# A change to a kernel

A Trainium2 kernel in raw Bass. Each change is traced through the code before it is run; then its result is given, and at the end why.

## The inputs

From the reference program:

~~~python
D_MODEL = 2048
BATCH = 1
SEQ = 256
DEPTH = 2
MIX_WIDTH = D_MODEL
HEAD_DIM = 128
ATTN_WIDTH = MIX_WIDTH // 2
N_HEADS = ATTN_WIDTH // HEAD_DIM
POOL_WIDTH = MIX_WIDTH - ATTN_WIDTH
POOL_WINDOWS = (2, 4, 8, 16)
N_POOL_GROUPS = len(POOL_WINDOWS)
POOL_GROUP = POOL_WIDTH // N_POOL_GROUPS
IN_WIDTH = 3 * ATTN_WIDTH + POOL_WIDTH
DILATED_CONFIGS = ((128, 1), (512, 4), (2048, 16))
Q_BLOCK = 64
ROPE_DIM = HEAD_DIM // 4
ROPE_THETA = 500000.0
D_FF = 4 * D_MODEL
EPS = 1e-6
NEG_BIG = -1e30
kernel_name = "hybrid_dilated_attn_multiscale_pool_encoder"
_drawn_inputs = setup_inputs
def setup_inputs(seed: int = 0) -> dict:
    key = jax.random.key(seed)
    ks = jax.random.split(key, 16)
    f32 = jnp.float32
    def gain(k, n):
        return 1.0 + 0.05 * jax.random.normal(k, (DEPTH, n), f32)
    x = jax.random.normal(ks[0], (BATCH, SEQ, D_MODEL), f32)
    positions = jnp.broadcast_to(jnp.arange(SEQ, dtype=jnp.int32), (BATCH, SEQ))
    return {
        "x": x,
        "positions": positions,
        "g_mix_pre": gain(ks[1], D_MODEL),
        "w_in": jax.random.normal(ks[2], (DEPTH, D_MODEL, IN_WIDTH), f32) * D_MODEL ** -0.5,
        "g_attn_out": gain(ks[3], ATTN_WIDTH),
        "w_pool": jax.random.normal(ks[4], (DEPTH, N_POOL_GROUPS, POOL_GROUP, POOL_GROUP), f32) * POOL_GROUP ** -0.5,
        "pool_scale": 1.0 + 0.1 * jax.random.normal(ks[5], (DEPTH, POOL_WIDTH), f32),
        "g_pool_out": gain(ks[6], POOL_WIDTH),
        "w_out": jax.random.normal(ks[7], (DEPTH, MIX_WIDTH, D_MODEL), f32) * MIX_WIDTH ** -0.5,
        "g_mix_post": gain(ks[8], D_MODEL),
        "g_ffn_pre": gain(ks[9], D_MODEL),
        "w_up": jax.random.normal(ks[10], (DEPTH, D_MODEL, D_FF), f32) * D_MODEL ** -0.5,
        "w_down": jax.random.normal(ks[11], (DEPTH, D_FF, D_MODEL), f32) * D_FF ** -0.5,
        "g_ffn_post": gain(ks[12], D_MODEL),
    }
def setup_inputs(seed=0):
    import zlib
    import numpy as np
    out = dict(_drawn_inputs(seed))
    spreads = {}
    factors = {}
    for name, (base, spread) in spreads.items():
        noise = np.random.default_rng([zlib.crc32(name.encode()), seed]).standard_normal(out[name].shape)
        drawn = base * np.exp(spread * noise) if base else spread * noise
        out[name] = __import__('jax').numpy.asarray(drawn.astype(out[name].dtype))
    for name, factor in factors.items():
        out[name] = (out[name] * factor).astype(out[name].dtype)
    return out
~~~

## The kernel

This version passes the check below. Parts that the changes do not touch are left out, as marked.

~~~python
import numpy as np
import concourse.bass as bass
from concourse import mybir
F32 = mybir.dt.float32
F32R = mybir.dt.float32r
I32 = mybir.dt.int32
ALU = mybir.AluOpType
ACT = mybir.ActivationFunctionType
AX = mybir.AxisListType
P = 128
D = 2048
SEQ = 256
DEPTH = 2
T = SEQ // P
HALF_W = D // 2
HEADS = HALF_W // 128
WINDOWS = (2, 4, 8, 16)
GROUP = HALF_W // len(WINDOWS)
D_FF = 4 * D
ROPE = 32
THETA = 500000.0
EPS = 1e-6
NEG_BIG = -1e30
CH = 512
KT = D // P
PAIRS = 4
FF_GROUPS = D_FF // D
UNITS_A = 8
CHUNKS = D // CH
HU_B1 = 2 * UNITS_A
HU_B2 = HU_B1 + CHUNKS
HU_F = HU_B2 + CHUNKS
HU_GROUP = 4 * CHUNKS
HU_LAYER = HU_F + FF_GROUPS * HU_GROUP
ACC_B1 = UNITS_A
ACC_B2 = ACC_B1 + CHUNKS
ACC_F = ACC_B2 + CHUNKS
ACC_LAYER = ACC_F + FF_GROUPS * 2 * CHUNKS
TB_Y = 4
TB_QK = 6
TB_H2 = 14
TB_F = 18
TB_LAYER = TB_F + FF_GROUPS * CHUNKS
XG_Y = 8
XG_O = 12
XG_H2 = 16
XG_LAYER = 24
SQ_Y = 8
SQ_B2 = 10
SQ_H2 = 18
SQ_F = 26
SQ_LAYER = 34
RS_X1, RS_P, RS_A, RS_POST1, RS_X2, RS_POST2 = 0, 2, 3, 4, 6, 8
RS_LAYER = 10
COL_X1, COL_P, COL_A, COL_POST1, COL_X2, COL_POST2 = 0, 2, 4, 6, 8, 10
G_MIX, G_FFN, G_ATTN, G_POOL, G_LAYER = 0, 16, 32, 40, 48
Y_ORDER = [(0, 0), (1, 0), (0, 1), (1, 1)]
def mix_order(t, c):
    return 4 * (c // 2) + 2 * t + c % 2
def ff_order(t, c):
    return 2 * c + t
BAND = P + max(WINDOWS) // 2
BAND_AT = SEQ - BAND
RING = 2 * PAIRS
RAW = PAIRS
XG_SLOTS = 2
T_INIT = 2 * CHUNKS
def trunc_bits(v, bits):
    m, e = np.frexp(v)
    return float(np.ldexp(np.trunc(np.ldexp(m, bits)), int(e) - bits))
def build(nc, x_in, positions, g_mix_pre, w_in, g_attn_out, w_pool, pool_scale, g_pool_out,
          w_out, g_mix_post, g_ffn_pre, w_up, w_down, g_ffn_post, out):
    top = [((nc.sbuf_base + 31) // 32) * 32]
    def region(nbytes):
        at = top[0]
        top[0] += (nbytes + 31) // 32 * 32
        assert top[0] <= nc.sbuf_usable_end, top[0]
        return at
    def at(name, shape, dtype, offset):
        return nc.alloc_sbuf_tensor_at(name, shape, dtype, offset=offset)
    def own(name, shape, dtype=F32):
        return at(name, shape, dtype, region(4 * int(np.prod(shape[1:]))))
    x = own("x", [P, T, D])
    raw = own("raw", [P, RAW, 2 * CH])
    w_hi = own("w_hi", [P, RING, 2 * CH], F32R)
    w_lo = own("w_lo", [P, RING, 2 * CH], F32R)
# ... lines 87 to 95 left out
    f_hi = at("f_hi", [P, KT, SEQ], F32R, r_f)
    f_lo = at("f_lo", [P, KT, SEQ], F32R, r_f + 4 * KT * SEQ)
# ... lines 98 to 119 left out
    rows_others = at("rows_others", [4 * KT, P], F32, r_f + 4 * P)
    gains_d = own("gains_d", [P, 2, DEPTH + 1, KT])
    gains_half = own("gains_half", [P, 2, DEPTH + 1, KT // 2])
    gain = own("gain", [P, G_LAYER])
    cos_t = own("cos_t", [P, T, ROPE // 2])
    sin_t = own("sin_t", [P, T, ROPE // 2])
    pos_i = own("pos_i", [P, T], I32)
    ss_x = own("ss_x", [P, T, CHUNKS])
    ss_post = own("ss_post", [P, T, CHUNKS])
    ss_p = own("ss_p", [P, T])
    mean_sq = own("mean_sq", [P, 12])
    rstd = own("rstd", [P, 12])
    neg_max = own("neg_max", [P, HEADS, T])
    den = own("den", [P, HEADS, T])
    rden = own("rden", [P, HEADS, T])
    minus_half = own("minus_half", [P, 2])
    ones = own("ones", [P, 1])
    warm = own("warm", [P, 1])
    rt = [own(f"rt{n}", [P, T, ROPE // 2]) for n in range(6)]
    rt_i = own("rt_i", [P, T, ROPE // 2], I32)
    pos_f = own("pos_f", [P, T])
    freq = own("freq", [P, ROPE // 2])
    acc_bank = [nc.alloc_psum_tensor(f"acc_bank{t}", [P, CH], F32) for t in range(T)]
    t_bank = [nc.alloc_psum_tensor(f"t_bank{n}", [P, CH], F32) for n in range(2)]
    s_bank = [nc.alloc_psum_tensor(f"s_bank{n}", [P, CH], F32) for n in range(2)]
    o_bank = nc.alloc_psum_tensor("o_bank", [P, CH], F32)
    ssa_bank = nc.alloc_psum_tensor("ssa_bank", [P, CH], F32)
    sem = nc.alloc_semaphore
    gains_loaded, others_loaded, pos_loaded = (sem("gains_loaded"), sem("others_loaded"),
                                               sem("pos_loaded"))
    ones_made, warm_done = sem("ones_made"), sem("warm_done")
# ... lines 151 to 154 left out
    stored = sem("stored")
    hi_made, lo_made, w_used = sem("hi_made"), sem("lo_made"), sem("w_used")
    acc_done = sem("acc_done")
    acc_free = [sem(f"acc_free{t}") for t in range(T)]
# ... lines 159 to 165 left out
    setup_done, gains_turned, gains_ready, gain_ready = (sem("setup_done"), sem("gains_turned"),
                                                         sem("gains_ready"), sem("gain_ready"))
    ident_made, table_step, band_ready, bias_ready = (sem("ident_made"), sem("table_step"),
                                                      sem("band_ready"), sem("bias_ready"))
    angle_ready, rope_table_ready = sem("angle_ready"), sem("rope_table_ready")
    pooled_done, pooled_ready, y_done, y_ready = (sem("pooled_done"), sem("pooled_ready"),
                                                  sem("y_done"), sem("y_ready"))
    rope_step = sem("rope_step")
    s_done, score_ready, max_ready = sem("s_done"), sem("score_ready"), sem("max_ready")
    exp_done, rden_ready, prob_ready = sem("exp_done"), sem("rden_ready"), sem("prob_ready")
    o_done, o_squared, o_summed = sem("o_done"), sem("o_squared"), sem("o_summed")
    ssa_done = sem("ssa_done")
    def h_cols(t):
        return slice(t * P, (t + 1) * P)
    def c_cols(c):
        return slice(c * CH, (c + 1) * CH)
    ld = bass.ds
    def f_out(dst, u, t):
        return dst[:, ld(u * 4, 4), h_cols(t)]
    def result_stands(eng, t, result, hu):
        if t == 0:
            eng.wait_ge(acc_done, result + 1)
        else:
            eng.wait_ge(w_used, RING + PAIRS * hu + PAIRS)
    with nc.Block() as block:
        @block.sync
        def _(sp):
            sp.dma_start(rows_mix[:, :], g_mix_pre.rearrange("l (k p) -> (l k) p", p=P)
                         ).then_inc(gains_loaded, 16)
            x_rows = x_in[0].rearrange("(t p) d -> t p d", p=P)
            sp.dma_start(x[:, 0, 0:D // 2], x_rows[0][:, 0:D // 2]).then_inc(x_loaded[0], 16)
            def load_half(w, l, row, col, hu):
                for p in range(PAIRS):
                    sp.wait_ge(lo_made, hu * PAIRS + p + 1)
                    src = w[ld(l, 1), ld(row + p * 2 * P, 2 * P), ld(col, CH)]
                    sp.dma_start(raw[:, p, :].rearrange("p (k c) -> p k c", k=2),
                                 src.rearrange("a (k p) c -> p (a k) c", p=P)
                                 ).then_inc(raw_loaded[p], 16)
            def load_unit(w, l, row, col, hu):
                load_half(w, l, row, col, hu)
                load_half(w, l, row + HALF_W, col, hu + 1)
            def load_post_row(g, l):
                src = g[ld(l, 1), :].to_broadcast([P, D])
                sp.dma_start(post_row[:, :], src).then_inc(post_row_loaded, 16)
            def load_group(l, g):
                hu = l * HU_LAYER + HU_F + g * HU_GROUP
                with sp.Fori(0, CHUNKS) as u:
                    load_unit(w_up, l, 0, g * D + u * CH, hu + u * 2)
                with sp.Fori(0, CHUNKS) as c:
                    load_unit(w_down, l, g * D, c * CH, hu + 2 * CHUNKS + c * 2)
            with sp.Fori(0, DEPTH) as l:
                hu = l * HU_LAYER
                with sp.Fori(0, 2) as u:
                    load_unit(w_in, l, 0, 3 * HALF_W + u * CH, hu + u * 2)
                sp.wait_ge(acc_done, l * ACC_LAYER + 1)
                sp.dma_start(w_pool_s[:, :, :],
                             w_pool[ld(l, 1)].rearrange("a g (c p) d -> p (a g c) d", p=P)
                             ).then_inc(pool_w_loaded, 16)
                sp.dma_start(scale_row[:, :], pool_scale[ld(l, 1), :].to_broadcast([P, HALF_W])
                             ).then_inc(scale_loaded, 16)
                with sp.Fori(0, 6) as u:
                    load_unit(w_in, l, 0, u * CH, hu + 4 + u * 2)
                sp.wait_ge(post_ready, T_INIT + l * 4 * CHUNKS)
                load_post_row(g_mix_post, l)
                with sp.Fori(0, CHUNKS) as c:
                    load_half(w_out, l, HALF_W, c * CH, hu + HU_B1 + c)
                with sp.Fori(0, CHUNKS) as c:
                    load_half(w_out, l, 0, c * CH, hu + HU_B2 + c)
                with sp.Fori(0, FF_GROUPS - 1) as g:
                    load_group(l, g)
                sp.wait_ge(post_ready, T_INIT + l * 4 * CHUNKS + 2 * CHUNKS)
                load_post_row(g_ffn_post, l)
                load_group(l, FF_GROUPS - 1)
            out_rows = out[0].rearrange("(t p) d -> t p d", p=P)
            for t in range(T):
                for c in range(CHUNKS):
                    sp.wait_ge(x_ready, 16 * DEPTH + t * CHUNKS + c + 1)
                    sp.dma_start(out_rows[t][:, c_cols(c)], x[:, t, c_cols(c)]).then_inc(stored, 16)
            sp.wait_ge(stored, 16 * T * CHUNKS)
        @block.tensor
        def _(pe):
            def pair(t, p, hu, half, hi, lo, k0, bank, first, last, result):
                slot = half * PAIRS + p
                begin, end = first and p == 0, last and p == PAIRS - 1
                if begin:
                    pe.wait_ge(acc_free[t], result + 1)
                if t == 0:
                    pe.wait_ge(lo_made, hu * PAIRS + p + 1 + RAW)
                for k in range(2):
                    kt = k0 + 2 * p + k
                    xh, xl = hi[:, kt, h_cols(t)], lo[:, kt, h_cols(t)]
                    wh = w_hi[:, slot, c_cols(k)]
                    wl = w_lo[:, slot, c_cols(k)]
                    pe.matmul(bank[:, :], xh, wh, start=begin and k == 0, stop=False)
                    pe.matmul(bank[:, :], xh, wl, start=False, stop=False)
                    mm = pe.matmul(bank[:, :], xl, wh, start=False, stop=end and k == 1)
                if t == 1:
                    mm.then_inc(w_used, 1)
                elif end:
                    mm.then_inc(acc_done, 1)
            def unit(hu, result, hi, lo, before=None):
                for n in range(4):
                    t, half = n // 2, n % 2
                    for p in range(PAIRS):
                        if before is not None:
                            before(n, p)
                        pair(t, p, hu + half, half, hi, lo, 8 * half, acc_bank[t],
                             half == 0, half == 1, result)
            def h_turns(l, h, which):
                for i in which:
                    t, c = i // CHUNKS, i % CHUNKS
                    pe.wait_ge(x_ready, l * 16 + 8 * h + i + 1)
                    if i >= 2:
                        pe.wait_ge(xg_ready, l * XG_LAYER + (0, XG_H2)[h] + i - 1)
                    for j in range(4):
                        tr = pe.transpose(t_bank[i % 2][:, h_cols(j)],
                                          x[:, t, c * CH + j * P:c * CH + (j + 1) * P],
                                          ident[:, :])
                    tr.then_inc(tb_done[i % 2], 1)
            def h_first_unit(l, h):
                def before(n, p):
                    if (n, p) == (1, 1):
                        h_turns(l, h, (4, 5))
                    if (n, p) == (2, 1):
                        h_turns(l, h, (6, 7))
                    if p % 2 == 0:
                        pe.wait_ge(st_lo, XG_SLOTS + l * XG_LAYER + (0, XG_H2)[h]
                                   + 2 * n + p // 2 + 1)
                return before
# ... lines 295 to 306 left out
            with pe.Fori(0, DEPTH) as l:
# ... lines 308 to 328 left out
                def pool_out(g):
                    pe.wait_ge(pooled_ready, l * 4 + g + 1)
                    if g < 2:
                        pe.wait_ge(pooled_ready, l * 4 + g + 3)
                    else:
                        pe.wait_ge(y_ready, l * 4 + g - 1)
                    for t in range(T):
                        for ct in range(2):
                            mm = pe.matmul(s_bank[g % 2][:, t * GROUP:(t + 1) * GROUP],
                                           pooled_t[:, 2 * g + ct, h_cols(t)],
                                           w_pool_s[:, 2 * g + ct, :], start=ct == 0, stop=ct == 1)
                    mm.then_inc(y_done, 1)
                def y_turn(i):
                    t, c = Y_ORDER[i]
                    pe.wait_ge(y_ready, l * 4 + 2 * c + 2)
                    if i >= 2:
                        pe.wait_ge(xg_ready, l * XG_LAYER + XG_Y + i - 1)
                    for j in range(4):
                        tr = pe.transpose(t_bank[i % 2][:, h_cols(j)],
                                          y[:, c, t, h_cols(j)], ident[:, :])
                    tr.then_inc(tb_done[i % 2], 1)
# ... lines 350 to 364 left out
                def scores(c):
                    for e in range(2):
                        pe.wait_ge(tb_free[e], l * 8 + 2 * c + 1)
                        if c == 0:
                            pe.wait_ge(y_ready, l * 4 + 3 + e)
                        else:
                            pe.wait_ge(score_ready, l * HEADS + 2 * c + e - 1)
                        for t in range(T):
                            mm = pe.matmul(s_bank[e][:, t * SEQ:(t + 1) * SEQ],
                                           qk_t[:, e, h_cols(t)], qk_t[:, e, SEQ:2 * SEQ],
                                           start=True, stop=True)
                        mm.then_inc(s_done, 1)
                def turn_probs(c):
                    for e in range(2):
                        pe.wait_ge(prob_ready, l * HEADS + 2 * c + e + 1)
                        pe.wait_ge(tb_free[e], l * 8 + 2 * c + 1)
                        for kt in range(T):
                            for t in range(T):
                                tr = pe.transpose(
                                    t_bank[e][:, kt * SEQ + t * P:kt * SEQ + (t + 1) * P],
                                    probs[:, e, t, h_cols(kt)], ident[:, :])
                        tr.then_inc(tb_done[e], 1)
# ... lines 387 to 418 left out
                def with_v1(n, p):
                    if (n, p) == (0, 2):
                        y_turn(0)
                        y_turn(1)
                    if (n, p) == (1, 2):
                        y_turn(2)
                        y_turn(3)
                    if (n, p) == (2, 2):
                        turn_qk(0)
                    if (n, p) == (3, 0):
                        scores(0)
# ... lines 430 to 469 left out
                def turn_f(g, u, t):
                    pe.wait_ge(f_ready, l * 32 + g * 8 + u * 2 + t + 1)
                    pe.wait_ge(flo_made, l * 32 + g * 8 + u * 2 + t + 1)
                    for j in range(4):
                        tr = pe.transpose(t_bank[t][:, h_cols(j)], act_f[:, t, h_cols(j)],
                                          ident[:, :])
                    tr.then_inc(tb_done[t], 1)
                def group(g, first, last):
                    hu = hu0 + HU_F + g * HU_GROUP
                    r = a0 + ACC_F + g * (2 * CHUNKS)
                    h_before = h_first_unit(l, 1) if first else None
                    def up_first(n, p):
                        if h_before is not None:
                            h_before(n, p)
                        if (n, p) == (3, 2):
                            turn_f(g, 0, 0)
                    unit(hu, r, h_hi, h_lo, up_first)
                    with pe.Fori(1, CHUNKS) as u:
                        def up_next(n, p):
                            if (n, p) == (1, 2):
                                turn_f(g, u - 1, 1)
                            if (n, p) == (3, 2):
                                turn_f(g, u, 0)
                        unit(hu + u * 2, r + u, h_hi, h_lo, up_next)
                    def down_first(n, p):
                        if (n, p) == (1, 2):
                            turn_f(g, CHUNKS - 1, 1)
                        if p == 0:
                            pe.wait_ge(flo_made, T + l * 32 + g * 8 + (3, 7, 4, 8)[n])
                    def down_last(n, p):
                        if (n, p) in ((2, 3), (3, 1)):
                            with pe.If(l < DEPTH - 1):
                                h_turns(l + 1, 0, (0, 1) if n == 2 else (2, 3))
                    unit(hu + 2 * CHUNKS, r + CHUNKS, f_hi, f_lo, down_first)
                    with pe.Fori(1, CHUNKS - 1 if last else CHUNKS) as c:
                        unit(hu + 2 * CHUNKS + c * 2, r + CHUNKS + c, f_hi, f_lo)
                    if last:
                        unit(hu + HU_GROUP - 2, r + 2 * CHUNKS - 1, f_hi, f_lo, down_last)
                group(0, True, False)
                with pe.Fori(1, FF_GROUPS - 1) as g:
                    group(g, False, False)
                group(FF_GROUPS - 1, False, True)
        @block.scalar
        def _(act):
            def split_hi(hu, half, which=range(PAIRS)):
                for p in which:
                    act.wait_ge(raw_loaded[p], hu * 16 + 16)
                    act.wait_ge(w_used, hu * PAIRS + p + 1)
                    act.copy(w_hi[:, half * PAIRS + p, :], raw[:, p, :]).then_inc(hi_made, 1)
            def stationary_hi(i, dst, slot, k):
                act.wait_ge(xg_ready, i + 1)
                act.copy(dst, xg[:, slot, :].rearrange("p (k n) -> p k n", k=k)).then_inc(st_hi, 1)
            def h_chunks(l, h, which):
                for i in which:
                    t, c = i // CHUNKS, i % CHUNKS
                    stationary_hi(l * XG_LAYER + (0, XG_H2)[h] + i,
                                  h_hi[:, 4 * c:4 * c + 4, h_cols(t)], i % 2, 4)
            def h_squares(l, h, t):
                for c in range(CHUNKS):
                    i = t * CHUNKS + c
                    act.wait_ge(x_ready, l * 16 + 8 * h + i + 1)
                    if h or i:
                        act.wait_ge(sq_done, l * SQ_LAYER + (0, SQ_H2)[h] + i)
                    act.activation(junk[:, :], x[:, t, c_cols(c)], ACT.Square,
                                   accum_out=ss_x[:, t, c:c + 1]).then_inc(sq_done, 1)
            def h_first_unit(l, h, hu):
                split_hi(hu + 1, 1, (1, 2, 3))
                h_squares(l, h, 0)
                h_chunks(l, h, range(4, 8))
                h_squares(l, h, 1)
            def take_proj(l, u, t):
                act.wait_ge(rstd_ready, T + l * RS_LAYER + RS_X1 + t + 1)
                result_stands(act, t, l * ACC_LAYER + u, l * HU_LAYER + u * 2 + 1)
                act.mul(proj_out(u, t), acc_bank[t][:, :], rstd[:, COL_X1 + t:COL_X1 + t + 1]
                        ).then_inc(acc_free[t], 1)
            def proj_out(u, t):
                if isinstance(u, int):
                    return proj[:, u, t, :]
                return proj[:, ld(u, 1), t, :].rearrange("p a c -> p (a c)")
            act.wait_ge(ones_made, 1)
            act.copy(warm[:, :], ones[:, :]).then_inc(warm_done, 1)
            x_rows = x_in[0].rearrange("(t p) d -> t p d", p=P)
            act.wait_ge(x_loaded[0], 16)
# ... lines 553 to 568 left out
            with act.Fori(0, DEPTH) as l:
# ... lines 570 to 588 left out
                def take_pooled(g):
                    act.wait_ge(pooled_done, l * 4 + g + 1)
                    act.copy(pooled_t[:, 2 * g:2 * g + 2, :],
                             s_bank[g % 2][:, :].rearrange("p (c n) -> p c n", c=2)
                             ).then_inc(pooled_ready, 1)
# ... lines 594 to 608 left out
                def take_qk(c):
                    for e in range(2):
                        act.wait_ge(tb_done[e], l * TB_LAYER + TB_QK + 2 * c + 1)
                        act.copy(qk_t[:, e, :], t_bank[e][:, :]).then_inc(tb_free[e], 1)
                def exponentials(c):
                    for e in range(2):
                        h = 2 * c + e
                        act.wait_ge(max_ready, l * HEADS + h + 1)
                        for t in range(T):
                            ex = act.activation(probs[:, e, t, :], probs[:, e, t, :], ACT.Exp,
                                                bias=neg_max[:, h, t:t + 1],
                                                accum_out=den[:, h, t:t + 1])
                            ex.then_inc(exp_done, 1)
# ... lines 622 to 627 left out
                def take_probs_t(c):
                    for e in range(2):
                        act.wait_ge(tb_done[e], l * TB_LAYER + TB_QK + 2 * c + 2)
                        act.copy(probs_t[:, e, :, :],
                                 t_bank[e][:, :].rearrange("p (k n) -> p k n", k=2)
                                 ).then_inc(tb_free[e], 1)
                def take_mix(t, c):
                    act.wait_ge(rstd_ready, T + l * RS_LAYER + RS_P + 1)
                    result_stands(act, t, a0 + ACC_B1 + c, hu0 + HU_B1 + c)
                    act.mul(acc[:, t, c_cols(c)], acc_bank[t][:, :],
                            rstd[:, COL_P + t:COL_P + t + 1]).then_inc(acc_free[t], 1)
# ... lines 639 to 657 left out
                def post_square(base, n, result, t, c):
                    act.wait_ge(acc_free[t], 1 + result + 1)
                    act.wait_ge(sq_done, l * SQ_LAYER + base + n)
                    act.activation(junk[:, :], acc[:, t, ld(c * CH, CH)], ACT.Square,
                                   accum_out=ss_post[:, t, ld(c, 1)]).then_inc(sq_done, 1)
                def mix_square(t, c):
                    post_square(SQ_B2, mix_order(t, c), a0 + ACC_B2 + c, t, c)
# ... lines 665 to 679 left out
                def activate(g, u, t):
                    act.wait_ge(rstd_ready, T + l * RS_LAYER + RS_X2 + t + 1)
                    result_stands(act, t, a0 + ACC_F + g * 8 + u,
                                  hu0 + HU_F + g * HU_GROUP + u * 2 + 1)
                    act.activation(act_f[:, t, :], acc_bank[t][:, :], ACT.Relu,
                                   scale=rstd[:, COL_X2 + t:COL_X2 + t + 1]
                                   ).then_inc(acc_free[t], 1)
                    act.wait_ge(acc_free[t], 1 + a0 + ACC_F + g * 8 + u + 1)
                    act.activation(act_f[:, t, :], act_f[:, t, :], ACT.Square
                                   ).then_inc(f_ready, 1)
                def f_chunk_hi(g, u, t):
                    act.wait_ge(tb_done[t], l * TB_LAYER + TB_F + g * 4 + u + 1)
                    act.copy(f_out(f_hi, u, t), t_bank[t][:, :].rearrange("p (k n) -> p k n", k=4)
                             ).then_inc(fhi_made, 1)
                def up_unit(g, u, hu):
                    activate(g, u, 0)
                    split_hi(hu + 2, 0)
                    f_chunk_hi(g, u, 0)
                    split_hi(hu + 3, 1, (0, 1, 2))
                    activate(g, u, 1)
                    split_hi(hu + 3, 1, (3,))
                    f_chunk_hi(g, u, 1)
                def group(g, first, last):
                    hu = hu0 + HU_F + g * HU_GROUP
                    if first:
                        h_first_unit(l, 1, hu)
                    with act.Fori(0, CHUNKS) as u:
                        up_unit(g, u, hu + u * 2)
                    if not last:
                        with act.Fori(0, CHUNKS) as c:
                            split_hi(hu + 8 + c * 2 + 2, 0)
                            split_hi(hu + 8 + c * 2 + 3, 1)
                        return
                    r = a0 + ACC_F + g * 8 + CHUNKS
                    with act.Fori(0, CHUNKS - 1) as c:
                        post_square(SQ_F, c * 2, r + c, 0, c)
                        split_hi(hu + 8 + c * 2 + 2, 0)
                        split_hi(hu + 8 + c * 2 + 3, 1)
                        post_square(SQ_F, c * 2 + 1, r + c, 1, c)
                    c = CHUNKS - 1
                    post_square(SQ_F, 2 * c, r + c, 0, c)
                    with act.If(l < DEPTH - 1):
                        split_hi(hu + HU_GROUP, 0)
                        h_chunks(l + 1, 0, (0, 1))
                        h_chunks(l + 1, 0, (2, 3))
                        split_hi(hu + HU_GROUP + 1, 1, (0,))
                    post_square(SQ_F, 2 * c + 1, r + c, 1, c)
                    act.wait_ge(sq_done, (l + 1) * SQ_LAYER)
                group(0, True, False)
                with act.Fori(1, FF_GROUPS - 1) as g:
                    group(g, False, False)
                group(FF_GROUPS - 1, False, True)
        @block.vector
        def _(dve):
            def split_lo(hu, half, which=range(PAIRS)):
                for p in which:
                    dve.wait_ge(hi_made, hu * PAIRS + p + 1)
                    slot = half * PAIRS + p
                    dve.tensor_tensor(w_lo[:, slot, :], raw[:, p, :],
                                      w_hi[:, slot, :].bitcast(F32), ALU.subtract
                                      ).then_inc(lo_made, 1)
            def scaled(i, slot, bank, g, k):
                dve.wait_ge(st_lo, i + 1)
                dve.tensor_tensor(
                    xg[:, slot, :].rearrange("p (k n) -> p k n", k=k),
                    bank[:, :].rearrange("p (k n) -> p k n", k=k),
                    gain[:, g:g + k, None].to_broadcast([P, k, CH // k]), ALU.mult
                    ).then_inc(xg_ready, 1)
            def mean(col, src):
                dve.tensor_scalar(src, src, 1.0 / D, EPS, ALU.mult, ALU.add,
                                  accum_out=mean_sq[:, col:col + 1]).then_inc(mean_ready, 1)
            def add_posts(l, h, which):
                for i in which:
                    t, c = i // CHUNKS, i % CHUNKS
                    col = (COL_POST2, COL_POST1)[h] + t
                    dve.wait_ge(rstd_ready, l * RS_LAYER + h * (RS_POST1 + T) + t + 1)
                    dve.wait_ge(post_ready, l * 4 * CHUNKS + h * (2 * CHUNKS)
                                + (ff_order, mix_order)[h](t, c) + 1)
                    dve.scalar_tensor_tensor(x[:, t, c_cols(c)], acc[:, t, c_cols(c)],
                                             rstd[:, col:col + 1], x[:, t, c_cols(c)],
                                             ALU.mult, ALU.add).then_inc(x_ready, 1)
            def h_chunks(l, h, which):
                for i in which:
                    dve.wait_ge(tb_done[i % 2], l * TB_LAYER + (0, TB_H2)[h] + i // 2 + 1)
                    scaled(l * XG_LAYER + (0, XG_H2)[h] + i, i % 2, t_bank[i % 2],
                           (G_MIX, G_FFN)[h] + 4 * (i % CHUNKS), 4)
            def mean_x(l, h, t):
                dve.wait_ge(sq_done, l * SQ_LAYER + (0, SQ_H2)[h] + 4 + 4 * t)
                mean((COL_X1, COL_X2)[h] + t, ss_x[:, t, :])
            def h_first_unit(l, h, hu):
                add_posts(l, h, (4, 5))
                split_lo(hu + 1, 1, (2, 3))
                mean_x(l, h, 0)
                h_chunks(l, h, (4, 5))
                add_posts(l, h, (6, 7))
                h_chunks(l, h, (6, 7))
            dve.sem_inc(lo_made, RAW)
            dve.sem_inc(flo_made, T)
            dve.memset(ones[:, :], 1.0).then_inc(ones_made, 1)
            dve.memset(rstd[:, :], 1.0).then_inc(setup_done, 1)
            dve.memset(acc[:, 1, :], 0.0).then_inc(setup_done, 1)
# ... lines 781 to 804 left out
            for n in range(2):
                src = s_bank[1][:, (2 + n) * KT:(3 + n) * KT]
                dve.tensor_copy(gains_half[:, n, 0:DEPTH, :],
                                src.rearrange("p (l k) -> p l k", l=DEPTH)).then_inc(gains_ready, 1)
            split_lo(1, 1, (0, 1))
            dve.wait_ge(gain_ready, 4)
# ... lines 811 to 813 left out
            with dve.Fori(0, DEPTH) as l:
# ... lines 815 to 844 left out
                def scale_pooled(g):
                    dve.wait_ge(y_done, l * 4 + g + 1)
                    row = scale_row[:, g * GROUP:(g + 1) * GROUP]
                    dve.tensor_tensor(y[:, g // 2, :, (g % 2) * GROUP:(g % 2 + 1) * GROUP],
                                      s_bank[g % 2][:, :].rearrange("p (t n) -> p t n", t=T),
                                      row[:, None, :].to_broadcast([P, T, GROUP]), ALU.mult
                                      ).then_inc(y_ready, 1)
# ... lines 852 to 866 left out
                dve.tensor_scalar(mean_sq[:, COL_P:COL_P + 2], ss_p[:, :], 1.0 / HALF_W, EPS,
                                  ALU.mult, ALU.add).then_inc(mean_ready, 1)
                def masked_scores(c):
                    for e in range(2):
# ... lines 871 to 874 left out
                        dve.scalar_tensor_tensor(
                            probs[:, e].rearrange("p t n -> p (t n)"), s_bank[e][:, :],
                            float(P) ** -0.5, bias[:, :, :].rearrange("p t n -> p (t n)"),
                            ALU.mult, ALU.add).then_inc(score_ready, 1)
                        dve.wait_ge(score_ready, l * HEADS + h + 1)
                        dve.tensor_reduce(neg_max[:, h, :], probs[:, e, :, :], AX.X, ALU.max,
                                          negate=True).then_inc(max_ready, 1)
                def normalised(c):
                    for e in range(2):
                        h = 2 * c + e
                        dve.wait_ge(exp_done, l * 2 * HEADS + 2 * h + 2)
                        dve.reciprocal(rden[:, h, :], den[:, h, :]).then_inc(rden_ready, 1)
                        dve.wait_ge(rden_ready, l * HEADS + h + 1)
                        dve.tensor_scalar(probs[:, e, 0, :], probs[:, e, 0, :], rden[:, h, 0:1],
                                          None, ALU.mult)
                        dve.tensor_scalar(probs[:, e, 1, :], probs[:, e, 1, :], rden[:, h, 1:2],
                                          None, ALU.mult).then_inc(prob_ready, 1)
                split_lo(hu0 + 16, 0)
                dve.wait_ge(bias_ready, 1)
# ... lines 894 to 913 left out
                def mixed(t, c):
                    result_stands(dve, t, a0 + ACC_B2 + c, hu0 + HU_B2 + c)
                    dve.scalar_tensor_tensor(acc[:, t, c_cols(c)],
                                             (acc_bank, s_bank)[c % 2][t][:, :],
                                             rstd[:, COL_A + t:COL_A + t + 1],
                                             acc[:, t, c_cols(c)], ALU.mult, ALU.add
                                             ).then_inc(acc_free[t], 1)
                def mean_post(base, n, col, t):
                    dve.wait_ge(sq_done, l * SQ_LAYER + base + n + 1)
                    mean(col + t, ss_post[:, t, :])
                dve.wait_ge(ssa_done, l + 1)
                dve.tensor_scalar(mean_sq[:, COL_A:COL_A + 2], ssa_bank[:, 0:2],
                                  1.0 / HALF_W, EPS, ALU.mult, ALU.add).then_inc(mean_ready, 1)
                dve.wait_ge(rstd_ready, T + l * RS_LAYER + RS_A + 1)
                mixed(0, 0)
# ... lines 929 to 947 left out
                def f_chunk_lo(g, u, t):
                    dve.wait_ge(fhi_made, l * 32 + g * 8 + u * 2 + t + 1)
                    dve.tensor_tensor(f_out(f_lo, u, t),
                                      t_bank[t][:, :].rearrange("p (k n) -> p k n", k=4),
                                      f_out(f_hi, u, t).bitcast(F32), ALU.subtract
                                      ).then_inc(flo_made, 1)
                def down_sum(g, c, t, first):
                    result_stands(dve, t, a0 + ACC_F + g * 8 + CHUNKS + c,
                                  hu0 + HU_F + g * HU_GROUP + 2 * CHUNKS + c * 2 + 1)
                    dst = acc[:, t, ld(c * CH, CH)]
                    if first:
                        dve.tensor_copy(dst, acc_bank[t][:, :]).then_inc(acc_free[t], 1)
                    else:
                        dve.tensor_tensor(dst, acc_bank[t][:, :], dst, ALU.add
                                          ).then_inc(acc_free[t], 1)
                def group(g, first, last):
                    hu = hu0 + HU_F + g * HU_GROUP
                    def up_unit(u, at_start):
                        split_lo(hu + u * 2 + 2, 0)
                        if at_start:
                            mean_x(l, 1, 1)
                        f_chunk_lo(g, u, 0)
                        split_lo(hu + u * 2 + 3, 1)
                        f_chunk_lo(g, u, 1)
                    if first:
                        h_first_unit(l, 1, hu)
                        up_unit(0, True)
                    with dve.Fori(1 if first else 0, CHUNKS) as u:
                        up_unit(u, False)
                    with dve.Fori(0, CHUNKS - 1 if last else CHUNKS) as c:
                        down_sum(g, c, 0, first)
                        split_lo(hu + 8 + c * 2 + 2, 0)
                        split_lo(hu + 8 + c * 2 + 3, 1)
                        down_sum(g, c, 1, first)
                    if not last:
                        return
                    c = CHUNKS - 1
                    for src, at_col in ((gains_d, G_MIX), (gains_half, G_ATTN)):
                        n = 2 * src.shape[3]
                        dve.tensor_copy(gain[:, at_col:at_col + n],
                                        src[:, :, ld(l + 1, 1), :].rearrange("p y a k -> p (y a) k")
                                        ).then_inc(gain_ready, 1)
                    down_sum(g, c, 0, first)
                    mean_post(SQ_F, ff_order(0, c), COL_POST2, 0)
                    add_posts(l + 1, 0, range(4))
                    with dve.If(l < DEPTH - 1):
                        dve.wait_ge(gain_ready, 4 + 2 * l + 2)
                        h_chunks(l + 1, 0, (0, 1))
                        split_lo(hu + HU_GROUP, 0, (0, 1, 2))
                        h_chunks(l + 1, 0, (2, 3))
                        split_lo(hu + HU_GROUP, 0, (3,))
                    down_sum(g, c, 1, first)
                    with dve.If(l < DEPTH - 1):
                        split_lo(hu + HU_GROUP + 1, 1, (0,))
                    mean_post(SQ_F, ff_order(1, c), COL_POST2, 1)
                    with dve.If(l < DEPTH - 1):
                        split_lo(hu + HU_GROUP + 1, 1, (1,))
# ... lines 1005 to 1010 left out
        def _(pool):
            def stationary_lo(i, hi, lo, slot, k):
                pool.wait_ge(st_hi, i + 1)
                pool.tensor_tensor(lo, xg[:, slot, :].rearrange("p (k n) -> p k n", k=k),
                                   hi.bitcast(F32), ALU.subtract).then_inc(st_lo, 1)
            def h_chunks(l, h, which):
                for i in which:
                    t, c = i // CHUNKS, i % CHUNKS
                    stationary_lo(l * XG_LAYER + (0, XG_H2)[h] + i,
                                  h_hi[:, 4 * c:4 * c + 4, h_cols(t)],
                                  h_lo[:, 4 * c:4 * c + 4, h_cols(t)], i % 2, 4)
            def h_first_unit(l, h):
                root(l, (RS_X1, RS_X2)[h], (COL_X1, COL_X2)[h])
                h_chunks(l, h, range(4, 8))
                root(l, (RS_X1, RS_X2)[h] + 1, (COL_X1, COL_X2)[h] + 1)
            def root(l, rs, col, n=1):
                pool.wait_ge(mean_ready, l * RS_LAYER + rs + 1)
                pool.tensor_tensor(rstd[:, col:col + n], mean_sq[:, col:col + n],
                                   minus_half[:, 0:n], ALU.pow).then_inc(rstd_ready, 1)
            def post_gain(l, h, t, c):
                pool.wait_ge(sq_done, l * SQ_LAYER + (SQ_F, SQ_B2)[h]
                             + (ff_order, mix_order)[h](t, c) + 1)
                part = acc[:, t, c_cols(c)]
                pool.tensor_tensor(part, part, post_row[:, c_cols(c)], ALU.mult
                                   ).then_inc(post_ready, 1)
            pool.sem_inc(st_lo, XG_SLOTS)
            pool.sem_inc(rstd_ready, T)
            pool.sem_inc(post_ready, T_INIT)
            pool.memset(ident[:, :], 0.0).then_inc(ident_made, 1)
            pool.memset(minus_half[:, :], -0.5).then_inc(table_step, 1)
            pool.wait_ge(ident_made, 1)
            pool.affine_select(ident[:, :], ident[:, :], [[-1, P]], ALU.not_equal, 1.0, base=0,
# ... lines 1043 to 1045 left out
            def step(ins):
                steps[0] += 1
                ins.then_inc(table_step, 1)
                pool.wait_ge(table_step, steps[0])
# ... lines 1050 to 1145 left out
            with pool.Fori(0, DEPTH) as l:
# ... lines 1147 to 1152 left out
                for i in range(4):
                    t, c = Y_ORDER[i]
                    stationary_lo(xg0 + XG_Y + i, f_hi[:, 8 + 4 * c:12 + 4 * c, h_cols(t)],
                                  f_lo[:, 8 + 4 * c:12 + 4 * c, h_cols(t)], i % 2, 4)
                root(l, RS_P, COL_P, 2)
                for c in range(CHUNKS):
                    stationary_lo(xg0 + XG_O + c, f_hi[:, 2 * c:2 * c + 2, :],
                                  f_lo[:, 2 * c:2 * c + 2, :], c % 2, 2)
                root(l, RS_A, COL_A, 2)
                pool.wait_ge(post_row_loaded, l * 32 + 16)
                for t, c in ((0, 0), (0, 1), (1, 0), (1, 1), (0, 2)):
                    post_gain(l, 1, t, c)
                root(l, RS_POST1, COL_POST1)
                post_gain(l, 1, 0, 3)
                h_chunks(l, 1, range(4))
                post_gain(l, 1, 1, 2)
                root(l, RS_POST1 + 1, COL_POST1 + 1)
                post_gain(l, 1, 1, 3)
                h_first_unit(l, 1)
                pool.wait_ge(post_row_loaded, l * 32 + 32)
                for c in range(CHUNKS - 1):
                    for t in range(T):
                        post_gain(l, 0, t, c)
                root(l, RS_POST2, COL_POST2)
                post_gain(l, 0, 0, CHUNKS - 1)
                with pool.If(l < DEPTH - 1):
                    h_chunks(l + 1, 0, range(4))
                root(l, RS_POST2 + 1, COL_POST2 + 1)
                post_gain(l, 0, 1, CHUNKS - 1)
_INS = ("x", "positions", "g_mix_pre", "w_in", "g_attn_out", "w_pool", "pool_scale", "g_pool_out",
        "w_out", "g_mix_post", "g_ffn_pre", "w_up", "w_down", "g_ffn_post")
def kernel(**inputs):
    import concourse.bacc as bacc
    from concourse.bass_utils import run_bass_kernel_spmd
    nc = bacc.Bacc("TRN2", target_bir_lowering=False, num_devices=1, dynamic_dma_scratch_size=1024)
    arrays, args = {}, []
    for name in _INS:
        a = np.ascontiguousarray(inputs[name])
        arrays[f"in_{name}"] = a
        args.append(nc.dram_tensor(f"in_{name}", a.shape, mybir.dt.from_np(a.dtype),
                                   kind="ExternalInput").ap())
    out = nc.dram_tensor("out", (1, SEQ, D), F32, kind="ExternalOutput").ap()
# ... lines 1195 to 1198 left out
~~~

## The check

Each version is built for the chip and then run in the instruction-level simulator with its race detector on. The run must end, and the outputs must be finite and agree with the reference within bounds. A version can fail by a data race, a semaphore race, a deadlock, NaN or inf, wrong values, a read of memory that it has not written, or a refusal by the build. The simulator fills memory that was never written with NaN and refuses most reads of bytes that still belong to an earlier tile.

## Change 1, to the kernel above

~~~diff
--- before.py
+++ after.py
@@ -175,6 +175,8 @@
     exp_done, rden_ready, prob_ready = sem("exp_done"), sem("rden_ready"), sem("prob_ready")
     o_done, o_squared, o_summed = sem("o_done"), sem("o_squared"), sem("o_summed")
     ssa_done = sem("ssa_done")
+    neg_made = sem("neg_made")
+    lo_landed = [sem(f"lo_landed{n}") for n in range(4)]
     def h_cols(t):
         return slice(t * P, (t + 1) * P)
     def c_cols(c):
@@ -187,6 +189,8 @@
             eng.wait_ge(acc_done, result + 1)
         else:
             eng.wait_ge(w_used, RING + PAIRS * hu + PAIRS)
+    def summed_unit(l, g, c):
+        return (l * (FF_GROUPS - 2) + g - 1) * (CHUNKS - 1) + c - 1
     with nc.Block() as block:
         @block.sync
         def _(sp):
@@ -263,6 +267,11 @@
                     mm.then_inc(w_used, 1)
                 elif end:
                     mm.then_inc(acc_done, 1)
+            def lo_by_dma(l, g, c):
+                def before(n, p):
+                    if n < 2 and p % 2:
+                        pe.wait_ge(lo_landed[2 * n + p // 2], 16 * summed_unit(l, g, c) + 16)
+                return before
             def unit(hu, result, hi, lo, before=None):
                 for n in range(4):
                     t, half = n // 2, n % 2
@@ -502,7 +511,8 @@
                                 h_turns(l + 1, 0, (0, 1) if n == 2 else (2, 3))
                     unit(hu + 2 * CHUNKS, r + CHUNKS, f_hi, f_lo, down_first)
                     with pe.Fori(1, CHUNKS - 1 if last else CHUNKS) as c:
-                        unit(hu + 2 * CHUNKS + c * 2, r + CHUNKS + c, f_hi, f_lo)
+                        unit(hu + 2 * CHUNKS + c * 2, r + CHUNKS + c, f_hi, f_lo,
+                             None if first or last else lo_by_dma(l, g, c))
                     if last:
                         unit(hu + HU_GROUP - 2, r + 2 * CHUNKS - 1, f_hi, f_lo, down_last)
                 group(0, True, False)
@@ -516,6 +526,12 @@
                     act.wait_ge(raw_loaded[p], hu * 16 + 16)
                     act.wait_ge(w_used, hu * PAIRS + p + 1)
                     act.copy(w_hi[:, half * PAIRS + p, :], raw[:, p, :]).then_inc(hi_made, 1)
+            def split_hi_neg(hu, half):
+                for p in range(PAIRS):
+                    split_hi(hu, half, (p,))
+                    if p % 2:
+                        act.mul(w_lo[:, half * PAIRS + p, :], raw[:, p, :], -1.0
+                                ).then_inc(neg_made, 1)
             def stationary_hi(i, dst, slot, k):
                 act.wait_ge(xg_ready, i + 1)
                 act.copy(dst, xg[:, slot, :].rearrange("p (k n) -> p k n", k=k)).then_inc(st_hi, 1)
@@ -706,9 +722,12 @@
                     with act.Fori(0, CHUNKS) as u:
                         up_unit(g, u, hu + u * 2)
                     if not last:
-                        with act.Fori(0, CHUNKS) as c:
-                            split_hi(hu + 8 + c * 2 + 2, 0)
-                            split_hi(hu + 8 + c * 2 + 3, 1)
+                        split = split_hi if first else split_hi_neg
+                        with act.Fori(0, CHUNKS - 1) as c:
+                            split(hu + 8 + c * 2 + 2, 0)
+                            split(hu + 8 + c * 2 + 3, 1)
+                        split_hi(hu + HU_GROUP, 0)
+                        split_hi(hu + HU_GROUP + 1, 1)
                         return
                     r = a0 + ACC_F + g * 8 + CHUNKS
                     with act.Fori(0, CHUNKS - 1) as c:
@@ -738,6 +757,13 @@
                     dve.tensor_tensor(w_lo[:, slot, :], raw[:, p, :],
                                       w_hi[:, slot, :].bitcast(F32), ALU.subtract
                                       ).then_inc(lo_made, 1)
+            def split_lo_even(l, g, c, hu, half):
+                for p in range(PAIRS):
+                    if p % 2 == 0:
+                        split_lo(hu, half, (p,))
+                    else:
+                        dve.wait_ge(neg_made, 4 * summed_unit(l, g, c) + 2 * half + p // 2 + 1)
+                        dve.sem_inc(lo_made, 1)
             def scaled(i, slot, bank, g, k):
                 dve.wait_ge(st_lo, i + 1)
                 dve.tensor_tensor(
@@ -974,12 +1000,20 @@
                         up_unit(0, True)
                     with dve.Fori(1 if first else 0, CHUNKS) as u:
                         up_unit(u, False)
-                    with dve.Fori(0, CHUNKS - 1 if last else CHUNKS) as c:
+                    with dve.Fori(0, CHUNKS - 1) as c:
                         down_sum(g, c, 0, first)
-                        split_lo(hu + 8 + c * 2 + 2, 0)
-                        split_lo(hu + 8 + c * 2 + 3, 1)
+                        if first or last:
+                            split_lo(hu + 8 + c * 2 + 2, 0)
+                            split_lo(hu + 8 + c * 2 + 3, 1)
+                        else:
+                            split_lo_even(l, g, c + 1, hu + 8 + c * 2 + 2, 0)
+                            split_lo_even(l, g, c + 1, hu + 8 + c * 2 + 3, 1)
                         down_sum(g, c, 1, first)
                     if not last:
+                        down_sum(g, CHUNKS - 1, 0, first)
+                        split_lo(hu + HU_GROUP, 0)
+                        split_lo(hu + HU_GROUP + 1, 1)
+                        down_sum(g, CHUNKS - 1, 1, first)
                         return
                     c = CHUNKS - 1
                     for src, at_col in ((gains_d, G_MIX), (gains_half, G_ATTN)):
@@ -1027,6 +1061,19 @@
                 pool.wait_ge(mean_ready, l * RS_LAYER + rs + 1)
                 pool.tensor_tensor(rstd[:, col:col + n], mean_sq[:, col:col + n],
                                    minus_half[:, 0:n], ALU.pow).then_inc(rstd_ready, 1)
+            def add_low_parts(l):
+                for g in range(1, FF_GROUPS - 1):
+                    for c in range(1, CHUNKS):
+                        for half in range(2):
+                            for p in (1, 3):
+                                k = 2 * half + p // 2
+                                row = g * D + half * HALF_W + p * 2 * P
+                                pool.wait_ge(neg_made, 4 * summed_unit(l, g, c) + k + 1)
+                                src = w_down[l, row:row + 2 * P, c_cols(c)]
+                                pool.dma_start(
+                                    w_lo[:, half * PAIRS + p, :].rearrange("p (k c) -> p k c", k=2),
+                                    src.rearrange("(k p) c -> p k c", p=P),
+                                    accum_op=ALU.add).then_inc(lo_landed[k], 16)
             def post_gain(l, h, t, c):
                 pool.wait_ge(sq_done, l * SQ_LAYER + (SQ_F, SQ_B2)[h]
                              + (ff_order, mix_order)[h](t, c) + 1)
@@ -1169,6 +1216,10 @@
                 root(l, RS_POST1 + 1, COL_POST1 + 1)
                 post_gain(l, 1, 1, 3)
                 h_first_unit(l, 1)
+                with pool.If(l < 1):
+                    add_low_parts(0)
+                with pool.If(l > 0):
+                    add_low_parts(1)
                 pool.wait_ge(post_row_loaded, l * 32 + 32)
                 for c in range(CHUNKS - 1):
                     for t in range(T):
~~~

### Trace

1. Hunks in order:
   - New semaphores `neg_made` and `lo_landed[0..3]`, and a counter `summed_unit`.
   - PE: `lo_by_dma` waits on `lo_landed` in down-units 1..3 of the middle groups.
   - ACT: `split_hi_neg` also writes `w_lo` for odd pairs and increments `neg_made`. The loop over `c` shrinks to three trips plus a plain tail.
   - DVE: `split_lo_even` keeps the subtract for even pairs. Odd pairs become a wait on `neg_made` plus `dve.sem_inc(lo_made, 1)`. The loop over `c` is peeled.
   - Pool: `add_low_parts` issues accumulating DMAs from `w_down` into `w_lo`, placed after `h_first_unit(l, 1)`.

2. Counting. With `FF_GROUPS = 4` and `CHUNKS = 4`, `summed_unit` is `(2l + g - 1) * 3 + c - 1`.
   - l=0, g=1, c=1 gives 0; l=0, g=2, c=1 gives 3; l=1, g=1, c=1 gives 6; l=1, g=2, c=3 gives 11.
   - ACT makes four `neg_made` increments per unit (two halves, p=1 and p=3). Before unit s the count is 4s.
   - DVE passes `c + 1` with hu `hu + 8 + 2c + 2`, which is unit c+1. Its targets are 4s+1, 4s+2, 4s+3, 4s+4, and Pool's `4s + k + 1` is the same series. The counts agree.

3. Peeled loops. The old fourth trip, c=3, used hu+8+6+2 = hu+16 and hu+17. `HU_GROUP` is 16, so the tails `hu + HU_GROUP` and `+ 1` match on both engines. DVE's tail keeps `down_sum` at c=3 for t=0, the splits, then t=1. The last group kept three trips before and still does. Nothing is lost here.

4. Values. Is `-raw + w` zero, losing the low part? `w_lo` is declared F32R, as is `w_hi`, so `act.mul(w_lo, raw, -1.0)` stores a rounded value. If rounding is symmetric in sign, that is `-w_hi`, and adding the source gives `w - w_hi`. Source rows: half 1, p=3 gives g*2048 + 1024 + 768, 256 rows, columns `c*512`. SP loaded `row + p*2*P` with `row = g*D + HALF_W`, the same bytes, split `(k p)` in both. The value is the intended one.

5. DMA legality. The queue is Pool. The Trainium skill's DMA page ties both accumulation and casting (an F32R destination always casts) to the software generator, so this queue is the right one. The destination has partitions in dim 0, then k of 2 and c of 512, contiguous within slot `half*4 + p`. Whether the add accepts F32R is not stated. Each DMA has 128*2 runs of 2 KiB, 16 per engine. The shown lines do not tell whether `dynamic_dma_scratch_size=1024` limits this.

6. Is `w_lo` safe around the DMA? For unit s, k=0: ACT waits `w_used`, copies to `w_hi`, multiplies into `w_lo`, and increments `neg_made` on completion. Pool waits for it and then issues. PE, at n=0, p=1, waits `lo_landed[0] >= 16s + 16`; n=1, p=3 uses index 3, matching `k = 2*half + p//2`. The t=1 passes follow in PE order. The next writer of that slot waits for `w_used`, incremented by the t=1 matmul after that wait. Only one DMA per `lo_landed[k]` is therefore in flight, so the partial increments of two DMAs cannot mix.

7. Can Pool block? It reaches `add_low_parts(0)` after the first up-unit of group 0, and its next work, `post_gain(l, 0, ...)`, needs the last group's squares. In the add loop its written waits are only on ACT, whose split depends on `raw_loaded` and `w_used`. PE at unit s+1 needs DMA s+1, which needs ACT only after unit s is used. The two `If` bodies cover l=0 and l=1. No cycle.

8. The stream on `lo_made`. Its users count in strict pair order: SP waits `lo_made >= hu*4 + p + 1` before reloading `raw[:, p]` with half hu, and PE waits `hu*4 + p + 1 + RAW`, with `RAW` = 4. Previously every increment after the initial `sem_inc` rode on a DVE subtract. Now a half H on DVE reads:
   - p=0: wait `hi_made >= 4H+1`, subtract with `.then_inc(lo_made, 1)` on completion.
   - p=1: wait `neg_made`, then `dve.sem_inc(lo_made, 1)`.
   - p=2: subtract with increment; p=3: wait and `sem_inc`.
   
   Before p=0 of half H the count is 4H+4. The subtract should bring 4H+5 and the `sem_inc` 4H+6.

9. Does anything make the `sem_inc` follow completion of the p=0 subtract? The wait before it is on `neg_made`, from ACT's multiply at p=1. That multiply depends on `raw_loaded[1]`, `w_used` and earlier ACT work, none of which depends on DVE's subtract of p=0 in the same half. The Trainium skill's PSUM page separates engine instructions from sequencer-only ones ("nop, sem ops"). The sequencer waits only for dispatch of the earlier ones, and a trailing increment is not a completion signal. So the `sem_inc` can land first, and 4H+5 is then reached while the subtract still reads `raw[:, 0, :]` and writes `w_lo[:, slot, :]`.

10. Who is released? SP for half H+1, p=0 waits `lo_made >= 4(H+1) + 1 = 4H+5` and then overwrites `raw[:, 0, :]`. PE for half H, p=0 waits `4H + 0 + 1 + 4 = 4H+5` and then reads `w_lo` slot `half*4`. Both waits can be met by either of two increments. The same holds for p=2 against p=3.

11. Does timing hide it? After `hi_made` for p=0, ACT runs a copy and a multiply of 1024 elements, about 1 us each, before `neg_made`. The DVE subtract is 1x fp32, about 1.2 us. On an idle DVE the subtract usually finishes first. When DVE starts late, behind `down_sum`, the margin narrows. That is timing, not an ordering edge, and a detector working on order does not credit it. The printed lines do not show whether the builder makes `sem_inc` an in-order completion. The initial `sem_inc(lo_made, RAW)` had no DVE work before it, so it settles nothing.

12. Does the odd pair itself hold? `neg_made` fires on the multiply's completion, and the copy to `w_hi` precedes it on ACT's strict FIFO. The `raw[:, 1]` reads and the `w_hi` write therefore precede the `sem_inc`. This closes for p=1 and p=3.

13. Weighing. Loop counts, addresses, the DMA completion protocol and Pool's place all hold. What stays open is `dve.sem_inc(lo_made, 1)` behind an unfinished subtract that increments the same semaphore. The waits at 4H+5 then have two possible increments, first in group 1, down-unit 1. The forecast is a semaphore race on `lo_made`, with a raw-buffer data race as its consequence. A pass remains possible if the increment is ordered behind the vector work.

Verdict before the run: it fails with a semaphore race (chance of passing: 39 in 100).

### Result

The version failed with a semaphore race.

~~~text
SemaphoreRace: DVE (I-7650) increments semaphore 117:lo_made from 205 to 206 and is not ordered after SP (I-8788)'s wait for it >= 205, which can be met by DVE (I-7632) (incremented it to 205) and also by this update: on hardware the wait may pass after either.
~~~

## Trying a fix

Steps 9 and 10 found it. Half 50 is group 1's first summed half: I-7632 is its p=0 subtract (205), I-7650 its p=1 `dve.sem_inc` (206). A repair can order each `sem_inc`, p=3 included, after the preceding subtract's increment, leaving SP and PE counts unchanged.

~~~diff
--- before.py
+++ after.py
@@ -764,4 +764,5 @@
                     else:
                         dve.wait_ge(neg_made, 4 * summed_unit(l, g, c) + 2 * half + p // 2 + 1)
+                        dve.wait_ge(lo_made, hu * PAIRS + p + RAW)
                         dve.sem_inc(lo_made, 1)
             def scaled(i, slot, bank, g, k):
~~~

For half 50 and p=1 the new wait is for 200 + 1 + 4 = 205, so 206 comes after the increment that SP's wait counted. For p=3 it is 207, set by the p=2 subtract. The wait rests only on earlier DVE work, so it adds no cycle. No total changes. What remains open is a fault that the first message hid, mainly the accumulating DMA: its F32R sum, its descriptor space, or its order against the ACT write. Chance of passing: 80 in 100.

The patched version passed the check.

The pass confirms that ordering each `sem_inc` behind the previous subtract's increment removes the reported race and that no other fault shows in the check; the patched version was not run on a chip. The patch cures the fault and keeps the whole change. It gives up only that DVE's queue could move past an odd pair while the even pair's subtract was still in flight.

## Why change 1 failed

The deciding rule is the Trainium skill's PSUM page: a sequencer increment can fire while earlier engine work is in flight. Among increments of the same size, one that a wait did not count is safe only when it is ordered after that wait or after the increments that it counted. Before the change each of these increments rode on a DVE subtract, and DVE's queue is strict FIFO. On a chip SP could then overwrite `raw` under the subtract (not run).

The trace in hindsight. The forecast was right. Steps 8 to 10 decided it, and they hold. Step 13 placed the race in group 1, down-unit 1, which matches. The result settles the doubt in step 11 for the check: the bare `sem_inc` gets no completion order behind vector work. The patched version, with the same `add_low_parts`, also settles in the check the doubts of step 5 about F32R accumulation and scratch size. For step 4's "If rounding is symmetric in sign" it shows only that the outputs stay within the bounds. The timing estimate of step 11 was not tested.

To carry over. When a change replaces an engine instruction's increment with a bare `sem_inc` on a counter shared with earlier engine instructions, check whether a wait or an explicit drain before it covers the previous instruction's completion. If neither does, and the `sem_inc` is not ordered after the waits for the earlier count either, a threshold meant for the earlier increment can be met by a later one of the same size.
